# A change to a kernel

A Trainium2 kernel in Tile. Each change is traced through the code before it is run; then its result is given, and at the end why.

## The inputs

From the reference program:

~~~python
D_MODEL = 1024
BATCH = 1
SEQ = 256
DEPTH = 2
HEAD_DIM = 64
N_MIXERS = 2
DSW_GROUPS = ((128, 1), (512, 4), (2048, 16))
DSW_N_GROUPS = len(DSW_GROUPS)
DSW_HEADS_PER_GROUP = D_MODEL // (2 * HEAD_DIM)
DSW_HEADS = DSW_N_GROUPS * DSW_HEADS_PER_GROUP
DSW_OUT_WIDTH = DSW_HEADS_PER_GROUP * HEAD_DIM
MOBA_HEADS = D_MODEL // HEAD_DIM
MOBA_BLOCK = 256
MOBA_TOPK = 3
MOBA_Q_CHUNK = 32
D_FF = 4 * D_MODEL
REL_BUCKETS = 32
REL_MAX_DISTANCE = 2048
BIAS_HEADS = max(DSW_HEADS, MOBA_HEADS)
N_A_LAYERS = (DEPTH + 1) // 2
N_B_LAYERS = DEPTH // 2
EPS = 1e-6
NEG = -1e30
SCALE = HEAD_DIM ** -0.5
N_META = 16
N_Q_HEADS = 8
N_KV_HEADS = 2
GROUP = N_Q_HEADS // N_KV_HEADS
ATTN_WIDTH = N_Q_HEADS * HEAD_DIM
KV_WIDTH = N_KV_HEADS * HEAD_DIM
WINDOW = 128
BLOCK = 128
CONV_CH = D_MODEL // 2
CONV_WIDTH = 31
N_BUCKETS = 32
MAX_DISTANCE = 128
D_FF_2 = 2816
N_EXPERTS = 8
TOP_K = 2
D_EXPERT = 1408
N_DENSE = (DEPTH + 1) // 2
N_MOE = DEPTH // 2
ALPHA = (2 * DEPTH) ** 0.25
def setup_inputs(seed=0):
    out = dict(first_inputs(seed))
    for name, value in second_inputs(seed + 1).items():
        if name != "x":
            out[name + "_2"] = value
    return out
def setup_inputs(seed=0):
    import zlib
    import numpy as np
    out = dict(_drawn_inputs(seed))
    spreads = {}
    factors = {'norm_mix': 3.956,
     'a_q_gain': 8.0,
     'a_k_gain': 8.0,
     'b_q_gain': 8.0,
     'b_k_gain': 8.0,
     'conv_b_2': 4.421,
     'conv_ln_g_2': 6.049,
     'conv_ln_b_2': 8.0,
     'sinks_2': 8.0,
     'rel_bias_2': 2.677}
    for name, (base, spread) in spreads.items():
        noise = np.random.default_rng([zlib.crc32(name.encode()), seed]).standard_normal(out[name].shape)
        drawn = base * np.exp(spread * noise) if base else spread * noise
        out[name] = __import__('jax').numpy.asarray(drawn.astype(out[name].dtype))
    for name, factor in factors.items():
        out[name] = (out[name] * factor).astype(out[name].dtype)
    return out
~~~

## The kernel

This version passes the check below. Parts that the changes do not touch are left out, as marked.

~~~python
import math
from contextlib import ExitStack
import numpy as np
import concourse.bass as bass
import concourse.tile as tile
from concourse import mybir
from concourse._compat import with_exitstack
from concourse.masks import make_identity
import concourse._compat as _compat
def _warn_once_fixed(msg, *args, **kwargs):
    kwargs.pop("level", None)
    pass
# ... lines 13 to 19 left out
F = mybir.dt.float32
FR = mybir.dt.float32r
BF = mybir.dt.bfloat16
# ... lines 23 to 25 left out
OP = mybir.AluOpType
# ... lines 27 to 29 left out
M = 16
L = M + S
HD = 64
NEG = -1e30
ALPHA = 4 ** 0.25
KF = 0.703952253
KT = 4
CW = 512
PT = 2
RAWB = 4
# ... lines 40 to 45 stand in the diff
    large = 16 + (np.log(nf / np.float32(16)) / np.float32(math.log(most / 16))
                  * np.float32(16)).astype(np.int32)
    return np.where(n < 16, n, np.minimum(large, 31))
def distance_tables():
    d = 255 - np.arange(VL)
    def hot(dist, most, ok):
        t = np.zeros((33, len(dist)), np.float32)
        i = np.arange(len(dist))
        t[_bucket(dist, most)[ok], i[ok]] = 1.0
        t[32, ~ok] = 1.0
        return t
    dm = 271 - np.arange(271)
    dd = 15 - np.arange(31)
    return np.concatenate([
        hot(d, 2048, (d >= 0) & (d <= 128)),
        hot(d, 2048, (d >= 0) & (d % 4 == 0)),
        hot(d, 2048, (d >= 0) & (d % 16 == 0)),
        hot(d, 2048, d >= 0),
        hot(d, 128, (d >= 0) & (d < 128)),
# ... lines 65 to 73 stand in the diff
    def add(self, w, rows, c0, cols, width=CW, whole=False):
        for c in range(c0, c0 + cols, width):
            cw = min(width, c0 + cols - c)
            kg = KT * CW // width
            for k in range(0, rows // 128, kg):
                self.plan.append((w, k, min(kg, rows // 128 - k), c, cw, whole))
    def free(self, i):
        return self.used > i if self.plan[i][5] else self.split > i
    def load(self):
        while self.loaded < len(self.plan):
            ring = [r for r in self.rings if len(r[2]) < r[1] or self.free(r[2][-r[1]])]
# ... lines 85 to 93 left out
            held.append(self.loaded)
            self.loaded += 1
    def step(self):
# ... lines 97 to 101 left out
        _, _, kt, _, cw, whole = self.plan[i]
        if whole:
            self.split += 1
            return True
        k0 = self.piece
        k1 = min(kt, k0 + max(1, PT * CW // cw) if cw > CW else k0 + PT)
        n = (k1 - k0) * cw
        hi = self.parts.tile([128, PT * CW], FR, name="whi", bufs=HB)[:, :n]
        lo = self.parts.tile([128, PT * CW], FR, name="wlo", bufs=HB)[:, :n]
# ... lines 111 to 117 stand in the diff
        self.piece = k1
        if k1 == kt:
            self.piece = 0
            del self.raw[i]
            self.split += 1
            self.load()
        return True
    def get(self, w, k, c):
        i = self.used
        assert self.plan[i][0] is w and self.plan[i][1] == k and self.plan[i][3] == c, (self.plan[i], k, c)
        while self.split <= i:
# ... lines 129 to 133 left out
    def done(self):
# ... lines 135 to 137 left out
        else:
            self.live -= self.hl.pop(i)[0]
        self.used += 1
@with_exitstack
def two_stacks_kernel(ctx: ExitStack, tc: tile.TileContext, tables,
# ... lines 143 to 145 left out
                      conv_ln_g, conv_ln_b, sinks, w_attn_proj, w_conv_proj, w_out, ln1_g, ln1_b,
                      ffn_w_gate, ffn_w_up, ffn_w_down, router, moe_w_gate, moe_w_up, moe_w_down,
                      ln2_g, ln2_b, out):
    nc = tc.nc
    consts = ctx.enter_context(tc.tile_pool(name="consts", bufs=1))
    state = ctx.enter_context(tc.tile_pool(name="state", bufs=1))
    raws = ctx.enter_context(tc.tile_pool(name="raws", bufs=RAWB))
    parts = ctx.enter_context(tc.tile_pool(name="parts", bufs=HB))
    work = ctx.enter_context(tc.tile_pool(name="work", bufs=2))
# ... lines 155 to 162 stand in the diff
    win = [w_in[0], w_in[1]]
    wap, wcp, wout = [w_attn_proj[0], w_attn_proj[1]], [w_conv_proj[0], w_conv_proj[1]], [w_out[0], w_out[1]]
    fg, fu, fd = ffn_w_gate[0], ffn_w_up[0], ffn_w_down[0]
    mg = [moe_w_gate[0, e] for e in range(8)]
    mu = [moe_w_up[0, e] for e in range(8)]
    md = [moe_w_down[0, e] for e in range(8)]
    A_COLS = [c + 512 * g for g in range(3) for c in (0, 1536)] + [3072, 3584, 4096]
    B_COLS = [0, 1024, 512, 1536, 2048, 2560]
    for c in A_COLS:
        W.add(a_qkv, D, c, 512)
    W.add(wo[0], 512, 0, D, D)
    W.add(w1[0], D, 0, 4096)
    W.add(w2[0], 4096, 0, D)
    for c in B_COLS:
        W.add(b_qkv, D, c, 512)
    W.add(wo[1], D, 0, D, D)
    W.add(w1[1], D, 0, 4096)
    W.add(w2[1], 4096, 0, D)
# ... lines 181 to 187 left out
    for l in range(2):
        W.add(win[l], D, 768, 1024)
        W.add(win[l], D, 0, 768, whole=True)
        W.add(win[l], D, 1792, 2048, whole=True)
        W.add(wap[l], 512, 0, D)
        W.add(wcp[l], 512, 0, D)
        W.add(wout[l], D, 0, D)
        if l == 0:
            for c in range(0, 2816, CW):
                cw = min(CW, 2816 - c)
                W.add(fg, D, c, cw)
                W.add(fu, D, c, cw)
            W.add(fd, 2816, 0, D)
        else:
            expert_plan(W)
# ... lines 203 to 209 stand in the diff
        return key in marks and clock[0] - marks[key] >= lag
    def lane(units, ready, first, second, rate=lambda: 1):
        todo, held = list(units), []
        while todo or held:
            for u in held:
                second(u)
            held = []
            yield
            while todo and len(held) < rate() and ready(todo[0]):
                held.append(todo.pop(0))
                first(held[-1])
            yield
    def tick(n=1):
        clock[0] += 1
        for _ in range(steps[0]):
            weights[0].step()
        for q in list(lanes):
            if next(q, "end") == "end":
                lanes.remove(q)
        due = [f for t, f in pend if t <= clock[0]]
        pend[:] = [p for p in pend if p[0] > clock[0]]
        for f in due:
# ... lines 232 to 240 stand in the diff
    def later(f, n=1):
        pend.append((clock[0] + n, f))
    def drain(n=1):
        while bg or pend or side or lanes:
            tick(n)
    def flush():
        while pend:
            tick(0)
    def products(o, ws, x, ms, start, stop):
        if len(ws) == 1:
            T.matmul(o, lhsT=ws[0][:, ms], rhs=x[0], start=start, stop=stop, skip_group_check=True)
        else:
            (hi, lo), (xh, xl) = ws, x
            T.matmul(o, lhsT=hi[:, ms], rhs=xh, start=start, stop=False, skip_group_check=True)
            T.matmul(o, lhsT=hi[:, ms], rhs=xl, start=False, stop=False, skip_group_check=True)
            T.matmul(o, lhsT=lo[:, ms], rhs=xh, start=False, stop=stop, skip_group_check=True)
    def wstat_rows(w, rows, X, ready, evac):
        nk = rows // 128
        acc = [psum.tile([128, 512], F, name="acc", bufs=4) for _ in range(4)]
        for k in range(0, nk, 2):
            kt, cw, ws = weights[0].get(w, k, 0)
            for j in range(kt):
                wait(lambda: ready(k + j))
                for m in range(8):
# ... lines 265 to 272 left out
                    if m % 4 == 3 and k + j < nk - 1:
                        tick()
    def wstat(w, rows, c0, cols, X, n, evac, nt=1, fine=0):
        nk = rows // 128
        for c in range(c0, c0 + cols, CW):
            acc = {}
            for k in range(0, nk, KT):
                kt, cw, ws = weights[0].get(w, k, c)
                sub = 1 if (c - c0) // CW < fine else kt
                for j0 in range(0, kt, sub):
                    for m in range(cw // 128):
# ... lines 284 to 289 left out
                        if k + j0 + sub == nk:
                            evac((c - c0) // 128 + m, o)
                        if m == cw // 128 - 1 and j0 + sub == kt:
                            weights[0].done()
                        if sub > 1 or m % 4 == 3 or m == cw // 128 - 1:
                            tick(nt)
    def xstat(w, rows, c, X, toks, evac, nt=1):
        acc = {}
        nk = rows // 128
        for k in range(0, nk, KT):
            kt, cw, ws = weights[0].get(w, k, c)
            for tt in range(toks):
# ... lines 302 to 304 left out
                ts = slice(tt * 128, tt * 128 + 128)
                for j in range(kt):
                    xh, xl = X(k + j)
                    hi, lo = ws[j]
                    T.matmul(o, lhsT=xh[:, ts], rhs=hi, start=(k + j == 0), stop=False)
                    T.matmul(o, lhsT=xh[:, ts], rhs=lo, start=False, stop=False)
                    T.matmul(o, lhsT=xl[:, ts], rhs=hi, start=False, stop=(k + j == nk - 1))
                    if toks == 1 and j == 1 and kt > 2:
                        tick(nt)
# ... lines 314 to 317 left out
                tick(nt)
# ... lines 319 to 332 left out
    W.load()
    rel1 = consts.tile([33, 24], F, name="rel1")
    G.dma_start(rel1[0:32], rel_bias)
    rel2 = consts.tile([33, 8], F, name="rel2")
    G.dma_start(rel2[0:32], rel_bias_2)
# ... lines 338 to 340 left out
    G.iota(iot, pattern=[[1, 128]], base=0, channel_multiplier=0, allow_small_or_imprecise_dtypes=True)
    before = consts.tile([128, 128], BF, name="before")
    G.memset(before, 1.0)
    G.affine_select(before, before, pattern=[[1, 128]], compare_op=OP.is_gt, fill=0.0, base=0, channel_multiplier=-1)
    ones = consts.tile([128, 128], BF, name="ones")
    G.memset(ones, 1.0)
# ... lines 347 to 361 left out
    def bias_tables():
        for i, (r, h0, nh, o, n) in enumerate((
# ... lines 364 to 373 left out
            G.dma_start(scr[i], t[:nh, :n])
# ... lines 375 to 385 left out
    def late_params():
        pb = p1.tile([128, 384], F, name="pT", bufs=5)[:104, :128]
        for i, (a, n) in enumerate(((emb_ln_g, 8), (emb_ln_b, 8), (ln1_g, 16), (ln1_b, 16), (ln2_g, 16), (ln2_b, 16))):
            r0 = (0, 8, 16, 32, 48, 64)[i]
            v = a.rearrange("(k p) -> k p", p=128) if i < 2 else a.rearrange("l (k p) -> (l k) p", p=128)
            G.dma_start(pb[r0:r0 + n], v)
        for i, a in enumerate((conv_b, conv_ln_g, conv_ln_b)):
            G.dma_start(pb[80 + 8 * i:88 + 8 * i], a.rearrange("l (k p) -> (l k) p", p=128))
        dwr = p1.tile([128, 384], F, name="pT", bufs=5)[:124, :256].rearrange("p (l c) -> p l c", l=2)
        for l in range(2):
            G.dma_start(dwr[:, l], conv_dw[l].rearrange("j (k p) -> (j k) p", p=128))
        G.dma_start(sinkb, bass.AP(tensor=sinks.tensor, offset=sinks.offset, ap=[[0, 128], [1, 16]]))
        rt = p1.tile([128, 384], F, name="pT", bufs=5)[:, :64]
        G.dma_start(rt.rearrange("p (k e) -> p k e", k=8), router[0].rearrange("(k p) e -> p k e", p=128))
# ... lines 400 to 410 left out
        for i in range(4):
            G.dma_start(mt[i], meta_tokens[:, 256 * i:256 * i + 256])
# ... lines 413 to 421 left out
    def split_into(hi, lo, src):
        A.activation(hi, src, AF.Copy)
        V.tensor_tensor(lo, src, hi.bitcast(F), op=OP.subtract)
    def rsqrt(xt, y, a):
        V.tensor_scalar(y.bitcast(I32), xt.bitcast(I32), -0.5, float(0x5f1ffff9), op0=OP.mult, op1=OP.add)
        s, c = -1.0, 2.38924456
        for i in range(3):
# ... lines 429 to 431 left out
            s, c = -0.5 * KF * KF, 1.5
    def falling(a):
        d = [list(i) for i in a.ap]
# ... lines 435 to 447 left out
    class Rms:
        def __init__(self, g0):
            self.g0 = g0
            self.x = new_x()
            self.sum = state.tile([128, L], F, name="sum2")[:, :S]
# ... lines 453 to 455 left out
        def take(self, k):
            g = par[:, self.g0 + k:self.g0 + k + 1]
            hk = h[:, k, M:]
            hi, lo = self.x[0][:, k, M:L], self.x[1][:, k, M:L]
            A.activation(hi, hk, AF.Copy, scale=g)
            V.scalar_tensor_tensor(lo, hk, g, hi.bitcast(F), op0=OP.mult, op1=OP.subtract)
        def square(self, k):
            hk = h[:, k, M:]
            if k == 0:
                A.activation(self.sum, hk, AF.Square)
            else:
                sq = temp(S)
                A.activation(sq, hk, AF.Square)
                V.tensor_tensor(self.sum, self.sum, sq, op=OP.add)
        def end(self):
# ... lines 471 to 474 left out
        def token_major(self):
# ... lines 476 to 485 left out
            V.tensor_scalar(self.r, y, KF, None, op0=OP.mult)
        def squared(self):
            y = temp(S)
            rsqrt(self.ms, y, temp(S))
            self.r2 = state.tile([128, L], F, name="mean")[:, :S]
            V.scalar_tensor_tensor(self.r2, y, KF * KF, y, op0=OP.mult, op1=OP.mult)
    class Norm:
        def __init__(self, beta, c0, g0, b0):
            self.beta, self.c0, self.n, self.g0, self.b0 = beta, c0, L - c0, g0, b0
            self.x = new_x()
            for j, p0 in ((L, g0), (L + 1, b0)):
                split_into(self.x[0][:, :, j], self.x[1][:, :, j], parb[:, p0:p0 + 8])
            self.s1 = state.tile([128, L], F, name="sum1")[:, :self.n]
            self.s2 = state.tile([128, L], F, name="sum2")[:, :self.n]
            self.ready = 0
        def col(self, p0, k):
            return parb[:, p0 + k:p0 + k + 1]
        def hk(self, k):
            return h[:, k, self.c0:]
        def evac(self, m, acc):
            if m < 4 and self.beta != 1.0:
                V.scalar_tensor_tensor(self.hk(m), self.hk(m), self.beta, acc, op0=OP.mult, op1=OP.add)
            else:
                assert m < 4 or self.ready == 4
                V.tensor_tensor(self.hk(m), self.hk(m), acc, op=OP.add)
            if m == 3:
                bg.append(self.shift())
            if m >= 4:
                self.add(m)
        def shift(self):
            n = self.n
            t = temp(n)
            V.tensor_tensor(t, self.hk(0), self.hk(1), op=OP.add)
# ... lines 519 to 524 stand in the diff
            A.activation(s, p[:, :n], AF.Copy)
            for k in range(4, 8):
                V.scalar_tensor_tensor(self.hk(k), self.hk(k), self.beta, s, op0=OP.mult, op1=OP.subtract)
            self.ready = 4
            for k in range(4):
                V.tensor_tensor(self.hk(k), self.hk(k), s, op=OP.subtract)
                self.add(k)
                yield
        def add(self, k):
            hk = self.hk(k)
            hi, lo = self.x[0][:, k, self.c0:L], self.x[1][:, k, self.c0:L]
            g = self.col(self.g0, k)
            A.activation(hi, hk, AF.Copy, scale=g)
            V.scalar_tensor_tensor(lo, hk, g, hi.bitcast(F), op0=OP.mult, op1=OP.subtract)
            if k == 0:
                A.activation(self.s2, hk, AF.Square)
            else:
                sq = temp(self.n)
                A.activation(sq, hk, AF.Square)
                V.tensor_tensor(self.s1, h[:, 0, self.c0:] if k == 1 else self.s1, hk, op=OP.add)
                V.tensor_tensor(self.s2, self.s2, sq, op=OP.add)
        def end(self):
# ... lines 547 to 551 left out
            self.mean = state.tile([128, L], F, name="mean")[:, :n]
            self.y = state.tile([128, L], F, name="rstd")[:, :n]
            msq = temp(n)
            A.activation(msq, p[:, :n], AF.Square)
            A.activation(self.mean, p[:, :n], AF.Copy)
            v = temp(n)
            V.scalar_tensor_tensor(v, q[:, :n], 1e-5, msq, op0=OP.add, op1=OP.subtract)
            rsqrt(v, self.y, temp(n))
            mark("norm")
        def fix(self, raw, n, o=None, p=128):
            t = temp(n)[:p]
            V.scalar_tensor_tensor(t, self.mean[:p], raw[:, n:n + 1], raw[:, :n], op0=OP.mult, op1=OP.subtract)
            o = t if o is None else o
# ... lines 565 to 582 stand in the diff
        if i < 3:
            G.dma_start(lgs[0][:, :, i, 0:128], skew(i, 0, 8, 128, 128))
            G.dma_start(lgs[0][:, :, i, 128:384], skew(i, 0, 8, 0, 256))
        else:
            A.dma_start(lgs[1][:, :, 0, 0:128], skew(3, 0, 16, 128, 128))
            A.dma_start(lgs[1][:, :, 0, 128:384], skew(3, 0, 16, 0, 256))
    def first_layer(l, rms, pool):
        marks.clear()
        nG, nH = (3, 8) if l == 0 else (1, 16)
        nv = 512 * nG if l == 0 else 1024
        o_kt = 4 if l == 0 else 8
        Lg = pool.tile([128, nH, nG, 384], F, name="Lg")
# ... lines 595 to 598 left out
        if l == 0:
            side.append(bias_tables())
            side.append(late_params())
        else:
            fill_bias(3)
        later(rms.end)
# ... lines 605 to 611 left out
        for i, sc in ((0, 0.125), (1, 1.0)):
            V.tensor_scalar(gs[:, i:i + 1], par[:, 32 + 2 * l + i:33 + 2 * l + i], sc * KF, None, op0=OP.mult)
        halves = ((0, slice(0, 128)), (1, slice(128, 384)))
        ob = {}
        def qk(g, i, dst):
# ... lines 617 to 619 left out
            def evac(tt, acc):
                accs.append(acc)
# ... lines 622 to 624 left out
                if tt == 1:
                    later(norm, 2)
            def norm():
# ... lines 628 to 630 left out
                for t in range(2):
# ... lines 632 to 635 left out
                    later(lambda t=t, zn=zn: turn(t, zn), 2 + t)
            def turn(tt, zn):
# ... lines 638 to 640 left out
                o = dst[:, :, tt * 128:tt * 128 + 128]
                A.activation(o if i else falling(o), p.rearrange("p (i t) -> p i t", i=4), AF.Copy,
                             scale=gs[:, i:i + 1])
                mark("qk", g, i, tt)
            return evac
        def vv(c):
            def evac(tt, acc):
                A.activation(v[:, tt, c:c + 512], acc, AF.Copy, scale=rms.r[:, tt:tt + 1])
                mark("v", c, tt)
            return evac
        qks, sp = {}, {}
        def scored(u):
            return all(since("qk", u[0], i, t) for i in range(2) for t in range(2))
        def score(u):
            g, i = u
            q, k = qks[g]
            hp = slice(64 * (i % 2), 64 * (i % 2) + 64)
            j = i % 8 // 2
            sp[u] = p = psum.tile([128, 512], F, name="st", bufs=3)
            T.matmul(p[:, 0:128], lhsT=q[hp, j, 0:128], rhs=k[hp, j, 0:128], start=True, stop=True)
            T.matmul(p[:, 128:384], lhsT=q[hp, j, 128:256], rhs=k[hp, j, 0:256], start=True, stop=True)
        def biased(u):
            g, i = u
            g = g if l == 0 else 0
            p = sp.pop(u)
# ... lines 666 to 668 left out
            mark("s", i, g)
        def exps(i):
            V.tensor_reduce(nmx[:, i], mx[:, i], AX.X, OP.max, negate=True)
            for t, c in halves:
                A.activation(Lg[:, i, :, c], Lg[:, i, :, c], AF.Exp, bias=nmx[:, i, t:t + 1],
                             accum_out=den[:, i, t:t + 1])
        def shares(i):
# ... lines 676 to 678 left out
            mark("p", i)
        def turns(u):
            i, g = u
            sp["t", u] = p = psum.tile([128, 512], F, name="st", bufs=3)
            for b in range(3):
                T.transpose(p[:, b * 128:b * 128 + 128], Lg[:, i, g, b * 128:b * 128 + 128], ident)
        def turned(u):
            i, g = u
            copy_out(Lg[:, i, g], sp.pop(("t", u))[:, :384])
            mark("t", i, g)
        def pv_ready(i):
            return (all(since("t", i, g) for g in range(nG)) and
                    all(since("v", c, t) for c in range(0, nv, 512) for t in range(2)))
# ... lines 692 to 694 left out
            o = ob[0][64 * (i % 2):64 * (i % 2) + 64]
            for g in range(nG):
                c = g * 512 + i * 64
                T.matmul(o[:, 0:256], lhsT=v[:, 0, c:c + 64], rhs=Lg[:, i, g, 0:256], start=(g == 0), stop=False,
                         skip_group_check=True)
                T.matmul(o[:, 128:256], lhsT=v[:, 1, c:c + 64], rhs=Lg[:, i, g, 256:384], start=False,
                         stop=(g == nG - 1), skip_group_check=True)
        def pv_out(i):
            if i % 2:
# ... lines 704 to 715 stand in the diff
                wait(lambda: since("s", 7, 0, lag=0))
            qks[g] = [pool.tile([128, 4, S], F, name="qk", bufs=4) for _ in range(2)]
            for i in range(2):
                xstat(a_qkv if l == 0 else b_qkv, D, cols[2 * g + i], Xf, 2, qk(g, i, qks[g][i]))
        for c in range(0, nv, 512):
            xstat(a_qkv if l == 0 else b_qkv, D, cols[(6 if l == 0 else 4) + c // 512], Xf, 2, vv(c))
        nrm = Rms(16 + 8 * l)
        def add_h(m, acc):
            V.tensor_tensor(h[:, m, M:], h[:, m, M:], acc, op=OP.add)
        wstat_rows(wo[l], 128 * o_kt, lambda k: (Ohi[:, k], Olo[:, k]), lambda k: since("o", k, lag=0), add_h)
# ... lines 726 to 731 left out
    def first_ffn(l, nrm, nxt, pool):
        ahi = pool.tile([128, 32, S], FR, name="ahi")
        alo = pool.tile([128, 32, S], FR, name="alo")
        later(nrm.end, 4)
# ... lines 736 to 753 left out
    class EmbNorm(Norm):
        def hk_real(self, k):
            return h[:, k, M:]
        def real(self, m, u):
            V.tensor_tensor(h[:, m, M:], h[:, m, M:], u, op=OP.add)
            assert m < 4 or self.ready == 4
            if m == 3:
                bg.append(self.shift())
# ... lines 762 to 774 left out
    with ExitStack() as ph:
        pool = ph.enter_context(tc.tile_pool(name="p4", bufs=1))
        norm = first_ffn(1, nrm, lambda: EmbNorm(1.0, 0, 0, 8), pool)
    def second_layer(l, norm, pool):
        first = l == 0
        c0 = 0 if first else M
        n = L - c0
        gx = pool.tile([128, 4, L + 30], F, name="gx")
        cv = pool.tile([128, 4, L], F, name="cv")
# ... lines 784 to 790 left out
        marks.clear()
# ... lines 792 to 798 left out
        V.tensor_copy(Lg[:, :, 145], sinkb[:, 8 * l:8 * l + 8])
        if first:
            Lm = pool.tile([128, 17], F, name="Lm")
            for g in range(2):
                for pr in range(2):
                    for mm in range(2):
                        hd = 4 * g + 2 * mm + pr
                        r0 = 64 * g + 32 * pr + 16 * mm
                        A.dma_start(Lm[r0:r0 + 16, 1:17], skew(6, hd, 1, 0, 16, rows=16)[:, 0])
# ... lines 808 to 816 stand in the diff
            for m in range(4):
                while not since("raw", 4 + m):
                    yield
                _, b = norm.fix(sga[:, m], L, gx[:, m, 30:])
                t, c = norm.fix(sga[:, 4 + m], L)
                A.activation(t, t, AF.Sigmoid, bias=c)
                yield
                V.scalar_tensor_tensor(gx[:, m, 30:], gx[:, m, 30:], b, t, op0=OP.add, op1=OP.mult)
                mark("gx", m)
                yield
        def raw(dst, a=0):
            def f(m, acc):
                A.activation(dst[:, m, a:a + acc.shape[1]], acc, AF.Copy)
                mark("raw", m)
            return f
        later(norm.end, 2)
        bg.append(prepare())
        Xd = sel_x(norm.x, 0, L + 2)
        wstat(win[l], D, 768, 1024, Xd, L + 2, raw(sga), fine=1)
        wait(lambda: since("h"))
        def dw(j, m):
            i = 104 + 124 * l + 4 * j + m
            return parb[:, i:i + 1]
        def conv():
            for m in range(4):
                while not since("gx", m):
                    yield
                o = cv[:, m, c0:]
                V.tensor_scalar(o, gx[:, m, c0:c0 + n], dw(0, m), parb[:, 80 + 4 * l + m:81 + 4 * l + m],
# ... lines 846 to 855 stand in the diff
            V.tensor_tensor(t, t, cv[:, 3, c0:], op=OP.add)
            yield
            p = psum.tile([128, 512], F, name="st", bufs=3)
            T.matmul(p[:, :n], lhsT=onesc, rhs=t, start=True, stop=True)
            s2 = temp(n)
            for m in range(4):
                V.tensor_tensor(cv[:, m, c0:], cv[:, m, c0:], p[:, :n], op=OP.subtract)
                q = temp(n)
                A.activation(q if m else s2, cv[:, m, c0:], AF.Square)
                if m:
                    V.tensor_tensor(s2, s2, q, op=OP.add)
            yield
            yield
            p = psum.tile([128, 512], F, name="st", bufs=3)
            T.matmul(p[:, :n], lhsT=onesc, rhs=s2, start=True, stop=True)
            xv = temp(n)
            V.tensor_scalar(xv, p[:, :n], 1e-5, None, op0=OP.add)
            y = temp(n)
            rsqrt(xv, y, temp(n))
# ... lines 875 to 886 stand in the diff
        Xk = lambda k: (h[:, k, :],)
        if first:
            qm = pool.tile([128, 4, M], F, name="qm")
        def qe(m, acc):
            q = qT[:, m, M:].rearrange("p (t c) -> p t c", c=128)
            A.activation(falling(q), acc[:, M - c0:].rearrange("p (t c) -> p t c", c=128), AF.Copy, scale=0.125)
            if first:
                V.tensor_scalar(falling(qm[:, m]), acc[:, 0:M], 0.125, None, op0=OP.mult)
        wstat(win[l], D, 0, 512, Xq, n, qe)
# ... lines 896 to 916 left out
        pts, ob, sp = {}, {}, {}
        def score(i):
            hp = slice(64 * (i % 2), 64 * (i % 2) + 64)
            g, m = i // 4, i // 2
            sp[i] = p = psum.tile([128, 512], F, name="st", bufs=3)
            T.matmul(p[:, C[0]], lhsT=qT[hp, m, M:M + 128], rhs=kT[hp, g, 0:145], start=True, stop=True)
            T.matmul(p[:, C[1]], lhsT=qT[hp, m, M + 128:], rhs=kT[hp, g, 0:273], start=True, stop=True)
        def biased(i):
            p = sp.pop(i)
# ... lines 926 to 929 left out
            mark("s", i)
        def exps(i):
            for t in range(2):
                A.activation(Lg[:, i, C[t]], Lg[:, i, C[t]], AF.Exp, bias=nmx[:, i, t:t + 1],
                             accum_out=den[:, i, t:t + 1])
        def shares(i):
            V.reciprocal(rden[:, i], den[:, i])
            for t in range(2):
                A.activation(Lg[:, i, C[t]], Lg[:, i, C[t]], AF.Copy, scale=rden[:, i, t:t + 1])
            mark("p", i)
        def turns(i):
            P = Lg[:, i]
            sp["a", i] = pa_ = psum.tile([128, 512], F, name="st", bufs=3)
# ... lines 943 to 945 left out
            sp["b", i] = pb_ = psum.tile([128, 512], F, name="st", bufs=3)
            T.transpose(pb_[:16, 0:128], P[:, 129:145], ident)
            T.transpose(pb_[:16, 128:256], P[:, 402:418], ident)
        def turned(i):
            copy_out(Lg[:, i, 0:384], sp.pop(("a", i))[:, :384])
            pts[i] = u = pool.tile([16, 256], F, name="pTb", bufs=3)
            copy_out(u, sp.pop(("b", i))[:16, :256])
            mark("t", i)
        def pv(i):
# ... lines 955 to 958 left out
            t, u = Lg[:, i], pts.pop(i)
            rows = slice(64 * (i % 2), 64 * (i % 2) + 64)
            vc = slice(64 * g, 64 * g + 64)
            mmv = lambda cols, a, b, st, sp: T.matmul(o[rows, cols], lhsT=a, rhs=b, start=st, stop=sp,
# ... lines 963 to 967 left out
        def pv_out(i):
            if i % 2:
                split_into(*(falling(a[:, i // 2, M:].rearrange("p (t c) -> p t c", c=128)) for a in (Oh, Ol)),
                           ob[0][:, :S].rearrange("p (t c) -> p t c", c=128))
                mark("o", i // 2)
        def meta():
# ... lines 974 to 984 left out
            A.activation(Lm, Lm, AF.Exp, bias=sm[:, 1:2], accum_out=sm[:, 2:3])
# ... lines 986 to 1005 left out
        wait(lambda: since("gx", 3) and not bg)
        bg.append(v_turn())
        if first:
            bg.append(meta())
        lanes.append(lane(range(8), lambda i: since("t", i) and not bg, pv, pv_out))
        lanes.append(lane(range(8), lambda i: since("p", i) and not bg, turns, turned))
        lanes.append(lane(range(8), lambda i: since("s", i), exps, shares))
        lanes.append(lane(range(8), lambda i: True, score, biased))
        wstat(win[l], D, 1792, 1024, Xq, n, raw(sga, c0))
        wstat(win[l], D, 2816, 1024, Xq, n, raw(sgc, c0))
# ... lines 1016 to 1023 stand in the diff
        wait(lambda: since("cu", lag=0))
        xm = (pool.tile([128, 8, L], FR, name="xmh"), pool.tile([128, 8, L], FR, name="xml"))
        def ce(m, acc):
            u = temp(n)
            V.tensor_tensor(u, acc, sgc[:, m, c0:], op=OP.mult)
            V.tensor_tensor(u, u, sga[:, m, c0:L], op=OP.add)
            split_into(xm[0][:, m, c0:], xm[1][:, m, c0:], u)
        wstat(wcp[l], 512, 0, D, lambda k: (cuh[:, k, c0:], cul[:, k, c0:]), n, ce)
        nrm = Norm(ALPHA, c0, 16 + 8 * l, 32 + 8 * l)
        wstat(wout[l], D, 0, D, lambda k: (xm[0][:, k, c0:], xm[1][:, k, c0:]), n, nrm.evac, fine=1)
        return nrm
    def second_ffn(norm, pool):
        ahi = pool.tile([128, 22, L], FR, name="ahi")
        alo = pool.tile([128, 22, L], FR, name="alo")
        x2 = (pool.tile([128, 8, L], FR, name="x2h"), pool.tile([128, 8, L], FR, name="x2l"))
# ... lines 1039 to 1045 stand in the diff
            for m in range(4):
                while not since("raw", 1, m):
                    yield
                t, b = norm.fix(graw[:, 0, m], L)
                A.activation(t, t, AF.Silu, bias=b)
                u, b = norm.fix(graw[:, 1, m], L)
                yield
                V.scalar_tensor_tensor(t, u, b, t, op0=OP.add, op1=OP.mult)
                split_into(ahi[:, m], alo[:, m], t)
                yield
        later(norm.end, 2)
        bg.append(prepare())
        Xd = sel_x(norm.x, 0, L + 2)
        X2 = lambda k: (x2[0][:, k, :], x2[1][:, k, :])
        for i, w in ((0, fg), (1, fu)):
            def early(m, acc):
                A.activation(graw[:, i, m], acc, AF.Copy)
                mark("raw", i, m)
            wstat(w, D, 0, CW, Xd, L + 2, early, fine=1 - i)
        wait(lambda: since("h"))
# ... lines 1066 to 1079 left out
    with ExitStack() as ph:
        pool = ph.enter_context(tc.tile_pool(name="p5", bufs=1))
        norm = second_layer(0, norm, pool)
    with ExitStack() as ph:
        pool = ph.enter_context(tc.tile_pool(name="p6", bufs=1))
        norm = second_ffn(norm, pool)
    with ExitStack() as ph:
        pool = ph.enter_context(tc.tile_pool(name="p7", bufs=1))
        norm = second_layer(1, norm, pool)
# ... lines 1089 to 1093 left out
        A.dma_start(t, bass.AP(tensor=a.tensor, offset=a.offset + D, ap=[[0, 128], [1, D]]))
    p = psum.tile([128, 512], F, name="acc", bufs=4)
    for k in range(8):
        xh, xl = norm.x[0][:, k, M:], norm.x[1][:, k, M:]
# ... lines 1098 to 1101 left out
    tick()
    tick()
    norm.end()
# ... lines 1105 to 1108 left out
    def route():
        lraw = pool.tile([8, S + 2], F, name="lraw")
        V.tensor_copy(lraw, p[:8, :S + 2])
        t, b = norm.fix(lraw, S, p=8)
        V.tensor_scalar(t, t, b, None, op0=OP.add)
# ... lines 1114 to 1128 left out
        V.tensor_tensor(gt[:, :, 0], m8[:, :, 1], m8[:, :, 0], op=OP.subtract)
# ... lines 1130 to 1144 left out
        T.matmul(q[:, 0:8], lhsT=before, rhs=sb[:, 0], start=True, stop=True)
        T.matmul(q[:, 8:16], lhsT=ones, rhs=sb[:, 0], start=True, stop=False)
        T.matmul(q[:, 8:16], lhsT=before, rhs=sb[:, 1], start=False, stop=True)
# ... lines 1148 to 1160 left out
    nm = norm.normalise(None)
    for _ in route():
        next(nm, 0)
# ... lines 1164 to 1167 left out
    for j in range(2):
        for t in range(2):
# ... lines 1170 to 1174 left out
            A.activation(yt[:, t, c], q, AF.Copy, scale=ALPHA)
    def experts(pool, base):
# ... lines 1177 to 1210 left out
        def expert(e):
# ... lines 1212 to 1216 left out
            def ge(_, acc):
                su[0] = pool.tile([128, 512], F, name="su", bufs=2)[:, :acc.shape[1]]
                A.activation(su[0], acc, AF.Silu)
            def ue(c):
                def f(_, acc):
                    n = acc.shape[1]
                    a = pool.tile([128, 512], F, name="a", bufs=2)[:, :n]
                    V.tensor_tensor(a, su[0], acc, op=OP.mult)
                    def turn():
                        q = psum.tile([128, 512], F, name="acc", bufs=4)
                        for j in range(n // 128):
                            T.transpose(q[:, 128 * j:128 * j + 128], a[:, 128 * j:128 * j + 128], ident)
                        j0 = c // 128
                        split_into(aTh[:, j0:j0 + n // 128], aTl[:, j0:j0 + n // 128],
                                   q[:, :n].rearrange("p (j s) -> p j s", s=128))
                    later(turn, 2)
                return f
# ... lines 1234 to 1241 stand in the diff
                    A.activation(ys[:, c:c + 512], acc, AF.Copy)
                    def scatter():
                        for t in range(2):
                            if e == 0:
                                nm = "o" if (t, c) == (1, 512) else "st"
                                ya[t, c] = psum.tile([128, 512], F, name=nm, bufs=1 if nm == "o" else 3)
                            T.matmul(ya[t, c], lhsT=oht[:, e, t], rhs=ys[:, c:c + 512], start=(e == 0), stop=(e == 7),
                                     skip_group_check=True)
                    later(scatter, 2)
# ... lines 1251 to 1255 left out
        for e in range(8):
            if e % 2 == 0 and e < 6:
                bg.append(gather(e + 2))
            expert(e)
            if e % 2:
                while bg:
                    tick()
        flush()
        for c in (0, 512):
            for t in range(2):
                V.tensor_tensor(yt[:, t, c:c + 512], yt[:, t, c:c + 512], ya[t, c], op=OP.add)
    with ExitStack() as ph:
# ... lines 1268 to 1274 stand in the diff
            experts(ph.enter_context(tc.tile_pool(name="p10", bufs=1)), 128)
    bs = pool.tile([128, 2, 2, 6], F, name="bs")
    mv = pool.tile([128, 2, 2], F, name="mv")
    for t in range(2):
        for j in range(2):
            V.bn_stats(bs[:, t, j], yt[:, t, 512 * j:512 * j + 512])
        V.bn_aggr(mv[:, t], bs[:, t])
    v1 = pool.tile([128, 2], F, name="v1")
    V.tensor_scalar(v1, mv[:, :, 1], 1e-5, None, op0=OP.add)
    r1 = pool.tile([128, 2], F, name="r1")
    rsqrt(v1, r1, pool.tile([128, 2], F, name="a1"))
    V.tensor_scalar(r1, r1, KF, None, op0=OP.mult)
    for t in range(2):
        for j in range(2):
            o = yt[:, t, 512 * j:512 * j + 512]
            V.tensor_scalar(o, o, mv[:, t, 0:1], r1[:, t:t + 1], op0=OP.subtract, op1=OP.mult)
# ... lines 1291 to 1299 left out
def kernel(**inputs):
    import concourse.bacc as _bacc
    import concourse.tile as _tile
    from concourse import mybir as _mybir
    from concourse.bass_utils import run_bass_kernel_spmd as _run
    nc = _bacc.Bacc("TRN2", target_bir_lowering=False, num_devices=1)
    arrays, args = {}, []
    for name, a in [("tables", distance_tables())] + [(n, np.ascontiguousarray(inputs[n])) for n in _INS]:
        arrays[f"in_{name}_dram"] = a
        args.append(nc.dram_tensor(f"in_{name}_dram", a.shape, _mybir.dt.from_np(a.dtype), kind="ExternalInput").ap())
    for i, (shape, dtype) in enumerate(_OUTS):
        dt = _mybir.dt.from_np(np.dtype(dtype))
        args.append(nc.dram_tensor(f"out_{i}_dram", shape, dt, kind="ExternalOutput").ap())
# ... lines 1313 to 1316 left out
~~~

## The check

Each version is built for the chip and then run in the instruction-level simulator with its race detector on. The run must end, and the outputs must be finite and agree with the reference within bounds. A version can fail by a data race, a semaphore race, a deadlock, NaN or inf, wrong values, a read of memory that it has not written, or a refusal by the build. The simulator fills memory that was never written with NaN and refuses most reads of bytes that still belong to an earlier tile. Tile gives a tile its slot at its first write; tiles of one tag take their slots in the order in which the code first writes them, while other ready work may be reordered; a deadlock over slots is found when the kernel is built.

## Change 1, to the kernel above

~~~diff
--- before.py
+++ after.py
@@ -40,6 +40,10 @@
 HB = 6
 VL = 383
 RATE = 2
+NLAG = 4
+AHEAD = 3.0
+BEHIND = 6.0
+CT = 3
 def _bucket(d, most):
     n = np.maximum(d, 0)
     nf = np.maximum(n, 1).astype(np.float32)
@@ -65,9 +69,26 @@
         hot(dm, 128, dm >= 0),
         hot(dd, 128, dd >= 0),
     ], axis=1)
+class Metered:
+    def __init__(self, engine, cost):
+        self.engine, self.cost, self.time = engine, cost, 0.0
+    def __getattr__(self, name):
+        f = getattr(self.engine, name)
+        def call(*a, **k):
+            self.time += self.cost(a, k)
+            return f(*a, **k)
+        return call
+def _elements(t):
+    return int(np.prod(t.shape[1:]))
+def _product_cost(a, k):
+    moving = k["rhs"] if "rhs" in k else a[2]
+    return _elements(moving) * (4 if moving.dtype == F else 1) / 2400
+def _vector_cost(a, k):
+    ts = [t for t in list(a) + list(k.values()) if hasattr(t, "shape")]
+    return max(0.2, 0.07 + max(map(_elements, ts)) / 960)
 class Weights:
-    def __init__(self, nc, pool, parts):
-        self.nc, self.parts = nc, parts
+    def __init__(self, nc, vector, pool, parts):
+        self.nc, self.vector, self.parts = nc, vector, parts
         self.rings = [(pool, RAWB, [])]
         self.plan, self.raw, self.hl = [], {}, {}
         self.loaded = self.split = self.piece = self.used = self.live = 0
@@ -111,7 +132,7 @@
         self.live += 1
         r = self.raw[i][:, k0:k1].rearrange("p k c -> p (k c)")
         nc.scalar.activation(hi, r, AF.Copy)
-        nc.vector.tensor_tensor(lo, r, hi.bitcast(F), op=OP.subtract)
+        self.vector.tensor_tensor(lo, r, hi.bitcast(F), op=OP.subtract)
         hl = self.hl.setdefault(i, [0])
         hl[0] += 1
         hl += [(hi[:, j * cw:j * cw + cw], lo[:, j * cw:j * cw + cw]) for j in range(k1 - k0)]
@@ -155,8 +176,8 @@
     psum = ctx.enter_context(tc.tile_pool(name="psum", bufs=1, space=bass.MemoryType.PSUM))
     dram = ctx.enter_context(tc.tile_pool(name="dram", bufs=1, space=bass.MemoryType.DRAM))
     ctx.enter_context(tc.manual_schedule())
-    V, A, T, G = nc.vector, nc.scalar, nc.tensor, nc.gpsimd
-    W = Weights(nc, raws, parts)
+    V, A, T, G = Metered(nc.vector, _vector_cost), nc.scalar, Metered(nc.tensor, _product_cost), nc.gpsimd
+    W = Weights(nc, V, raws, parts)
     a_qkv, b_qkv = a_w_qkv[0], b_w_qkv[0]
     wo = [a_w_o[0], b_w_o[0]]
     w1, w2 = [ffn_w1[0], ffn_w1[1]], [ffn_w2[0], ffn_w2[1]]
@@ -203,7 +224,7 @@
     pend, bg, side, lanes = [], [], [], []
     clock, steps = [0], [2]
     weights = [W]
-    marks = {}
+    marks, last = {}, [0.0]
     def mark(*key):
         marks[key] = clock[0]
     def since(*key, lag=1):
@@ -232,9 +253,16 @@
             f()
         for q in list(lanes):
             next(q)
-        for q in [side] + [bg] * n:
-            if q and next(q[0], "end") == "end":
-                q.pop(0)
+        V.time = max(V.time, T.time - BEHIND)
+        for turn in range(4):
+            before = V.time
+            for q in (bg, side):
+                if q and (V.time < T.time + AHEAD or T.time == last[0] and turn == 0):
+                    if next(q[0], "end") == "end":
+                        q.pop(0)
+            if V.time == before:
+                break
+        last[0] = T.time
     def wait(f):
         while not f():
             tick()
@@ -519,6 +547,7 @@
             V.tensor_tensor(t, t, self.hk(2), op=OP.add)
             V.tensor_tensor(t, t, self.hk(3), op=OP.add)
             yield
+            yield
             p = psum.tile([128, 512], F, name="st", bufs=3)
             T.matmul(p[:, :n], lhsT=onesc, rhs=t, start=True, stop=True)
             s = temp(n)
@@ -565,18 +594,22 @@
             V.scalar_tensor_tensor(o, t, -KF, self.y[:p], op0=OP.mult, op1=OP.mult)
             return o, raw[:, n + 1:n + 2]
         def normalise(self, x2):
-            for k in range(8):
-                hk = self.hk(k)
-                V.tensor_tensor(hk, hk, self.mean, op=OP.subtract)
-                V.scalar_tensor_tensor(hk, hk, KF, self.y, op0=OP.mult, op1=OP.mult)
-                g, b = self.col(self.g0, k), self.col(self.b0, k)
-                if x2:
-                    A.activation(x2[0][:, k, self.c0:], hk, AF.Identity, scale=g, bias=b)
-                    V.tensor_scalar(hk, hk, g, b, op0=OP.mult, op1=OP.add)
-                else:
-                    A.activation(hk, hk, AF.Identity, scale=g, bias=b)
-                if x2:
-                    V.tensor_tensor(x2[1][:, k, self.c0:], hk, x2[0][:, k, self.c0:].bitcast(F), op=OP.subtract)
+            g, b = [self.col(self.g0, k) for k in range(8)], [self.col(self.b0, k) for k in range(8)]
+            for s in range(10):
+                if s < 8:
+                    hk = self.hk(s)
+                    V.tensor_tensor(hk, hk, self.mean, op=OP.subtract)
+                    V.scalar_tensor_tensor(hk, hk, KF, self.y, op0=OP.mult, op1=OP.mult)
+                k = s - 1
+                if 0 <= k < 8:
+                    hk = self.hk(k)
+                    if x2:
+                        A.activation(x2[0][:, k, self.c0:], hk, AF.Identity, scale=g[k], bias=b[k])
+                    A.activation(hk, hk, AF.Identity, scale=g[k], bias=b[k])
+                k = s - 2
+                if k >= 0 and x2:
+                    V.tensor_tensor(x2[1][:, k, self.c0:], self.hk(k), x2[0][:, k, self.c0:].bitcast(F),
+                                    op=OP.subtract)
                 yield
     lgs = {}
     def fill_bias(i):
@@ -704,12 +737,13 @@
                 split_into(*(falling(t[:, i // 2].rearrange("p (t c) -> p t c", c=128)) for t in (Ohi, Olo)),
                            ob[0][:, :S].rearrange("p (t c) -> p t c", c=128))
                 mark("o", i // 2)
+        free = lambda: 2 if side or bg else 3
         units = [(g, i) for g in range(3) for i in range(8)] if l == 0 else [(i // 8, i) for i in range(16)]
         lanes.append(lane(range(nH), pv_ready, pv, pv_out))
         lanes.append(lane([(i, g) for i in range(nH) for g in range(nG)], lambda u: since("p", u[0]), turns, turned,
-                          lambda: 3 - len([1 for u in sp if u[0] != "t"])))
+                          lambda: free() - len([1 for u in sp if u[0] != "t"])))
         lanes.append(lane(range(nH), lambda i: all(since("s", i, g) for g in range(nG)), exps, shares))
-        lanes.append(lane(units, scored, score, biased, lambda: min(RATE, 3 - len(sp))))
+        lanes.append(lane(units, scored, score, biased, lambda: min(RATE, free() - len(sp))))
         cols = A_COLS if l == 0 else B_COLS
         for g in range(3 if l == 0 else 2):
             if g == 2:
@@ -808,9 +842,7 @@
                         A.dma_start(Lm[r0:r0 + 16, 0:1], bass.AP(
                             tensor=sinks.tensor, offset=sinks.offset + 8 * l + hd, ap=[[0, 16], [1, 1]]))
         def prepare():
-            yield from [0] * 3
-            wait_norm = lambda: since("norm", lag=0)
-            while not wait_norm():
+            while not since("norm", lag=NLAG):
                 yield
             yield from norm.normalise(None)
             mark("h")
@@ -846,10 +878,13 @@
                                 op0=OP.mult, op1=OP.add)
                 for j in range(1, 31):
                     V.scalar_tensor_tensor(o, gx[:, m, c0 + j:c0 + j + n], dw(j, m), o, op0=OP.mult, op1=OP.add)
-                    if j % 3 == 0:
+                    if j % CT == 0:
                         yield
             mark("conv")
         def conv_norm():
+            yield from conv()
+            while not since("s", 7):
+                yield
             t = temp(n)
             V.tensor_tensor(t, cv[:, 0, c0:], cv[:, 1, c0:], op=OP.add)
             V.tensor_tensor(t, t, cv[:, 2, c0:], op=OP.add)
@@ -875,12 +910,16 @@
             for m in range(4):
                 o = cv[:, m, c0:]
                 V.scalar_tensor_tensor(o, o, KF, y, op0=OP.mult, op1=OP.mult)
+            while not since("sig"):
+                yield
+            for m in range(4):
+                o = cv[:, m, c0:]
                 A.activation(o, o, AF.Silu, scale=parb[:, 88 + 4 * l + m:89 + 4 * l + m],
                              bias=parb[:, 96 + 4 * l + m:97 + 4 * l + m])
                 split_into(cuh[:, m, c0:], cul[:, m, c0:], o)
             mark("cu")
             yield
-        side.append(conv())
+        side.append(conv_norm())
         ocu = new_x()
         Oh, Ol, cuh, cul = ocu[0][:, 0:4, :L], ocu[1][:, 0:4, :L], ocu[0][:, 4:8, :L], ocu[1][:, 4:8, :L]
         Xq = lambda k: (h[:, k, c0:],)
@@ -1016,8 +1055,7 @@
         wait(lambda: not (bg or lanes))
         for t in (sga, sgc):
             A.activation(t[:, :, c0:L], t[:, :, c0:L], AF.Sigmoid)
-        wait(lambda: since("conv", lag=0))
-        bg.append(conv_norm())
+        mark("sig")
         def ae(m, acc):
             V.tensor_tensor(sga[:, m, c0:L], acc, sga[:, m, c0:L], op=OP.mult)
         wstat(wap[l], 512, 0, D, lambda k: (Oh[:, k, c0:], Ol[:, k, c0:]), n, ae, fine=1)
@@ -1039,7 +1077,7 @@
         marks.clear()
         graw = pool.tile([128, 2, 4, L + 2], F, name="graw")
         def prepare():
-            while not since("norm", lag=0):
+            while not since("norm", lag=NLAG):
                 yield
             yield from norm.normalise(x2)
             mark("h")
@@ -1234,8 +1272,6 @@
             for c in range(0, 1408, CW):
                 xstat(mg[e], D, c, X, 1, ge)
                 xstat(mu[e], D, c, X, 1, ue(c))
-            tick()
-            tick()
             ys = pool.tile([128, D], F, name="ys", bufs=1)
             def de(c):
                 def f(_, acc):
@@ -1268,7 +1304,7 @@
         experts(ph.enter_context(tc.tile_pool(name="p9", bufs=1)), 0)
     most = nc.values_load(cnt[0:1, 0:1], min_val=0, max_val=S)
     with tc.If(most > 128):
-        again = Weights(nc, raws, parts)
+        again = Weights(nc, V, raws, parts)
         expert_plan(again)
         weights[0] = again
         with ExitStack() as ph:
~~~

### Trace

1. Diff in order.
 - New constants `NLAG`, `AHEAD`, `BEHIND`, `CT`; no storage.
 - `Metered` wraps vector and tensor calls and sums an estimated cost.
 - `Weights` takes `vector`; its `lo` subtract is issued through it.
 - `V`, `T` become wrapped; `last` holds the previous T time.
 - `tick` runs `bg` and `side` by the V/T meter, up to four turns.
 - `shift` gets a second yield before its `st` matmul.
 - `normalise` becomes a 10-trip pipeline; h is scaled on A.
 - First-layer lanes get `free()`, limiting `st` tiles to 2 or 3.
 - `prepare` waits `lag=NLAG` in both places.
 - `conv` goes inside `conv_norm`, on `side`, with waits on `("s", 7)` and `"sig"`.
 - Two ticks before `ys` go; `again` gets `V`.

2. Wrapper operands. `T.matmul` calls pass `rhs=`; `T.transpose(p, x, ident)` has `a[2]` = `ident`. Both have `shape` and `dtype`. `_elements` of a [128,1] operand gives 1. Enums and floats have no `shape`. The wrapper returns `f(*a, **k)`, so the emitted instruction is unaltered.

3. Can `tick` stall for ever? In `wait`, if V is far ahead and nothing is issued on T, `T.time == last[0] and turn == 0` forces one step per tick. If lanes issue on T, they are finite. So liveness holds. The other side: while T does issue and V.time >= T.time + 3, `bg` gets no step at all, and `assert m < 4 or self.ready == 4` depends on `bg`.

4. That assertion, for `wstat(wout[l], D, 0, D, ..., fine=1)`. `shift` is appended at m=3. Ticks before m=4's evac: one after m=3, then chunk c=512, k=0, `sub`=4, which ticks at each of m=0..3. Five in total. `shift` needs three `next` calls to set `ready = 4`, and a fourth for `add(1)`, which first writes `s1`; `add(4)` reads `s1`. Tick 1 takes two calls (the second adds no V time and breaks), tick 2 the third, and the fourth comes by tick 3 provided V is under T + 3.

5. Is V under T + 3 there? A product step at n=272 costs 272/2400 = 0.113. Chunk 0 of wout: 8 k x 4 m x 3 = 96 products, 10.9 of T. V: 4 evacs at 0.35 and 4 splits at 1.14, about 6. `wcp` costs V about 8.5 + 4.5 = 13 against T 10.9. `wap` costs V 2.8 + 4.5 and the `cu` step 1.4, against 10.9. Summed: V about 28 plus a split burst near 5, T 32.7. The start must therefore be no higher than about +2 to have room.

6. Start value at `mark("sig")`. Forced steps could push V far ahead if conv were late. Conv is 4 x 31 x 0.35 = 44. After `wait(lambda: since("h"))` the moving operand is plain F, factor 4: 0.453 per product. The 2048 columns of gates alone give 16 x 8 x 0.453 = 58 of T, with q (14.5) before them. These `win` pieces are `whole=True`, so there are no V splits. Conv and the lane work fit, and V falls toward T - 6. At wout's m=3 V is about level with or below T, so the four calls fit in five ticks. The shared weight plan does not change this. For `fd`, 22 k-tiles give more ticks and more T time.

7. PSUM `st`, three slots, second layer. A lane's `first` in one tick is evacuated at the top of the next, so its tiles are held while `side` runs. Score holds 1, `turns` holds 2 (`"a"`, `"b"`). Would a conv_norm `st` tile be a fourth, with its V reader queued ahead of the release? `while not since("s", 7): yield` keeps it until the last biased is a tick old, so 2 + 1 = 3. Each conv_norm `p` is read by V or A in the same step, with no yield between. `turns` also needs `not bg`, so meta does not add to it. The lines of `meta` and `v_turn` are left out.

8. First layer. At the middle `next` all held tiles have been released, and turns + scores are at most `free()`. `free()` is 2 when `side or bg` is non-empty; `bg` appended after that point by an evac meets the top `next` first. Thus one slot remains for a background step.

9. Temps in `conv_norm`. `t` and `s2` live over yields. Prepare's `fix` temps are over, because conv needs `gx` 3. `y` is consumed before the `"sig"` wait, so no temp is held over that long wait. `biased` is partly hidden.

10. `cuh`/`cul` are bound after `side.append(conv_norm())`, but no tick lies between. Readers: `wait(lambda: since("cu", lag=0))` stands before `ce`. Removing the `"conv"` wait is harmless: `yield from conv()` now orders it. `marks.clear()` precedes all of this, so `"sig"` and `("s", 7)` are fresh per layer.

11. `normalise` by hand. s=0: V on h[0]. s=1: V on h[1], A writes x2[0] and then h for k=0. s=2: V subtract for k=0. s=8: A for k=7. s=9: V lo for k=7. A's x2[0] is read from h before A overwrites it, and the values match hi/lo of the same affine. `mark("h")` follows the generator. In routing, `next(nm, 0)` now needs nine calls instead of eight; whether lines 1164 to 1167 exhaust `nm` is not printed.

12. Experts without two ticks. For c=1024 the last evac schedules `turn` at clock+2; xstat's own tick gives +1. The down product reads aT tiles 0..3 at k=0, whose j==1 tick gives +2, so `turn` is emitted; tiles 8..10 are read at k=8. The down acc plus `turn`'s q is two of four `acc` slots. `ys` of the previous expert was read by its scatter long before.

13. Bias fill. `biased` reads the Lg that `bias_tables` fills on `side`, and `scored` gates only on qk. Side steps now depend on the meter. Early xstat ticks cost T 4 x 3 x 512/2400 = 2.56 each, against about 1.1 of split work on V, so side gets one to four steps per tick where it had one. The fill order and any gate are in left-out lines.

14. Weighing. No certain fault appears. The riskiest new access is conv_norm's `st` matmul amid held lane tiles, closed by `while not since("s", 7)`; next is the `ready == 4` assertion, closed by five ticks with V not ahead. The hidden drain of `nm` and the hidden bias timing leave some risk. The forecast is a pass.

Verdict before the run: it passes the check (chance of passing: 73 in 100).

### Result

The version read memory that it had not written, or went out of bounds.

~~~text
RuntimeError: Attempt to read data for sbuf tensor Lg_202 (id: 36) accessed memory that's uninitialized
~~~

## Trying a fix

The message names an SBUF tensor `Lg` read before its bytes were written; it does not say which layer's. The likely one is `first_layer`'s at l = 0: `side.append(bias_tables())` fills it, presumably through `fill_bias(i)` in left-out lines, while `scored(u)` asks only for `qk` marks before `biased` reads `Lg`. Previously `side` got one step per `tick`. Now it gets none while V.time >= T.time + AHEAD and T advances, and `if V.time == before: break` allows only one step without V work. Step 13 counted one to four steps and missed both limits. At the start each `lo` split costs V about 1.14 before T has products, so the fill can slip behind group 0's scores. The repair must order each group's score after its fill. A mark in `fill_bias`, tested in `scored`, does that and keeps the meter.

~~~diff
--- before.py
+++ after.py
@@ -620,4 +620,5 @@
             A.dma_start(lgs[1][:, :, 0, 0:128], skew(3, 0, 16, 128, 128))
             A.dma_start(lgs[1][:, :, 0, 128:384], skew(3, 0, 16, 0, 256))
+        mark("bias", i)
     def first_layer(l, rms, pool):
         marks.clear()
@@ -684,5 +685,6 @@
         qks, sp = {}, {}
         def scored(u):
-            return all(since("qk", u[0], i, t) for i in range(2) for t in range(2))
+            return (since("bias", u[0] if l == 0 else 3, lag=0) and
+                    all(since("qk", u[0], i, t) for i in range(2) for t in range(2)))
         def score(u):
             g, i = u
~~~

A group's score, and so its `biased`, is now issued only after both DMAs of its fill. If scores stall, `wait` keeps ticking and an idle T forces a `side` step, so the fill arrives; no tile is added and `free()` still leaves one `st` slot. The mark comes after `marks.clear()`. The remaining risks are left-out lines: a fill that bypasses `fill_bias`, which would never end, and the unseen drain of `nm`, which needs nine calls. A pass is more likely. Chance of passing: 71 in 100.

The patched version passed the check.

The run confirms that ordering each group's score after its fill removes the read; the patched version was not run on a chip. That the fills at l = 0 go through `fill_bias` was a guess at left-out lines. The run bears it out, since scoring could not start otherwise. The patch cures the fault and gives up only scoring ahead of a fill. `fill_bias(3)` shows no printed gate on `bias_tables` having written its scratch.

## Why change 1 failed

Tile orders a read only after writes already traced; a write emitted later cannot serve it. This rule comes from the tool, and the code and the runs bear it out here. Before the change the fixed pace of `for q in [side] + [bg] * n:`, one `side` step in every tick, alone kept the fills ahead. A chip would be harmed: old SBUF bytes would be taken as the bias, and the later fill would overwrite the logits.

The trace in hindsight. Step 13 went wrong. It saw that "`scored` gates only on qk" and that "Side steps now depend on the meter", then claimed "side gets one to four steps per tick" from T against split work. It left out V's other work and step 3's own finding that the generators get no step once V is 3 ahead and T issues. It ended by pointing at left-out lines, and step 14 kept it as a leftover risk, though the printed lines show no gate in `scored` that orders the fill before use.

Step 3 proved that `tick` does not stall, which is not order. Step 4's second call in one tick needs V below `T.time + AHEAD`, because a step is forced only on `turn == 0`, so its count rests on steps 5 and 6. Those are estimates, not bounds. Step 12 holds for `ys`: `later(scatter, 2)` emits an expert's last scatter no later than in the next expert's gate product, before that expert's `ys` is first written. The patched version keeps the lines of these steps and passed, so none of them hid a second fault that the check finds.

To carry over. When a change makes a background generator's steps conditional, list every buffer it fills and find, for each reader, what puts it after that fill at every step rate: a gate, a drain or a direct call earlier in the code; a reader protected only by the old fixed step rate is the first suspect.
